# A change to a kernel

A Trainium2 kernel in raw Bass. Each change is traced through the code before it is run; then its result is given, and at the end why.

## The inputs

From the reference program:

~~~python
D_MODEL = 2048
BATCH = 1
SEQ = 256
DEPTH = 1
MEM_LEN = 256
XA_HEADS = 4
XA_HEAD_DIM = D_MODEL // XA_HEADS
MIX_WIDTH = D_MODEL
POOL_WIDTH = MIX_WIDTH // 2
POOL_WINDOWS = (2, 4, 8, 16)
POOL_GROUP = POOL_WIDTH // len(POOL_WINDOWS)
DN_HEAD_DIM = 128
DN_WIDTH = MIX_WIDTH - POOL_WIDTH
DN_HEADS = DN_WIDTH // DN_HEAD_DIM
DN_CONV = 4
DN_CHUNK = 64
IN_WIDTH = POOL_WIDTH + 4 * DN_WIDTH + 2 * DN_HEADS
D_FF = 256 * ((8 * D_MODEL // 3 + 255) // 256)
FFN_CONV = 3
EPS = 1e-6
HEAD_DIM = 128
MIX_WIDTH_2 = D_MODEL
NSA_HEADS = MIX_WIDTH_2 // 2 // HEAD_DIM
NSA_KV_GROUPS = 2
NSA_HPG = NSA_HEADS // NSA_KV_GROUPS
MOBA_HEADS = MIX_WIDTH_2 // 2 // HEAD_DIM
CMP_LEN = 32
CMP_STRIDE = 16
CMP_HIDDEN = HEAD_DIM
SEL_LEN = 64
SEL_TOPK = 16
WINDOW = 512
MOBA_BLOCK = 256
MOBA_TOPK = 3
D_FF_2 = 4 * D_MODEL
ROPE_THETA = 10000.0
NSA_Q_CHUNK = 64
MOBA_Q_CHUNK = 16
NSA_Q_W = NSA_HEADS * HEAD_DIM
NSA_KV_W = NSA_KV_GROUPS * HEAD_DIM
NSA_GATE_W = 3 * NSA_HEADS
def setup_inputs(seed=0):
    out = dict(first_inputs(seed))
    for name, value in second_inputs(seed + 1).items():
        if name != "x":
            out[name + "_2"] = value
    return out
def setup_inputs(seed=0):
    import zlib
    import numpy as np
    out = dict(_drawn_inputs(seed))
    spreads = {}
    factors = {'mix_norm_g': 3.356,
     'pool_scale': 4.976,
     'dn_norm_g': 6.804,
     'xa_norm_g': 8.0,
     'mem_norm_g': 8.0,
     'ffn_norm_g': 4.615,
     'ffn_conv_b': 8.0,
     'final_norm_g': 2.804,
     'b_ada_2': 3.421,
     'pre_norm_mix_2': 3.849,
     'post_norm_mix_2': 11.135,
     'cmp_k_pos_2': 8.0,
     'cmp_v_pos_2': 19.36,
     'pre_norm_ffn_2': 3.583,
     'post_norm_ffn_2': 12.682}
    for name, (base, spread) in spreads.items():
        noise = np.random.default_rng([zlib.crc32(name.encode()), seed]).standard_normal(out[name].shape)
        drawn = base * np.exp(spread * noise) if base else spread * noise
        out[name] = __import__('jax').numpy.asarray(drawn.astype(out[name].dtype))
    for name, factor in factors.items():
        out[name] = (out[name] * factor).astype(out[name].dtype)
    return out
~~~

## The kernel

This version passes the check below. Parts that the changes do not touch are left out, as marked.

~~~python
import numpy as np
from contextlib import ExitStack, contextmanager
import concourse.bass as bass
from concourse import mybir
F32 = mybir.dt.float32
F32R = mybir.dt.float32r
ALU = mybir.AluOpType
ACT = mybir.ActivationFunctionType
AX = mybir.AxisListType
P = 128
T = 256
NH = T // P
D = 2048
KT = D // P
EPS = 1e-6
NEG = -1e30
BA = 1024
# ... lines 18 to 28 left out
UK = 4
NSLOT = 4
# ... lines 31 to 39 left out
def constant_table():
    parts, at, n = [], {}, 0
    def put(name, a):
        nonlocal n
        a = np.asarray(a, np.float32).reshape(P, -1)
        at[name] = (n, a.shape[1])
        parts.append(a)
        n += a.shape[1]
    i = np.arange(P)
# ... lines 49 to 66 stand in the diff
           * (np.float32(10000.0) ** (-np.arange(0, P, 2, dtype=np.float32) / P))[None, :])
    put("cos", np.cos(ang).reshape(NH, P, 64).transpose(1, 0, 2))
    put("sin", np.sin(ang).reshape(NH, P, 64).transpose(1, 0, 2))
    t = np.arange(T)
# ... lines 71 to 76 stand in the diff
    m = []
    for w in (2, 4, 8, 16):
        b = ((t[:, None] <= t[None, :]) & (t[:, None] > t[None, :] - w)).astype(np.float32)
# ... lines 80 to 123 left out
def program(nc, A, out):
    PH = plan()
    order = list(PH.values())
    with ExitStack() as ctx:
        sems = {}
        def S(name):
            if name not in sems:
                sems[name] = ctx.enter_context(nc.semaphore(name))
            return sems[name]
        def fixed(name, shape, dt=F32):
            return ctx.enter_context(nc.sbuf_tensor(name, shape, dt))
# ... lines 135 to 163 left out
        flat = fixed("flat", [P, 1024])
        fbx = [flat[:, 512 * i:512 * i + 512] for i in range(2)]
# ... lines 166 to 171 stand in the diff
            return at + (ring0 - at) % 4096
# ... lines 173 to 181 left out
        GP = ctx.enter_context(nc.psum_tensor("GP", [P, 4, 512], F32))
        TA = ctx.enter_context(nc.psum_tensor("TA", [P, 1024], F32))
        TB = ctx.enter_context(nc.psum_tensor("TB", [P, 1024], F32))
        def C(name, lo=0, n=None):
            a, w = CAT[name]
            return cst[:, a + lo:a + (w if n is None else lo + n)]
# ... lines 188 to 195 left out
        ident = C("ident")
        def rows(ap, n):
            return ap.unsqueeze(1).broadcast_to([ap.shape[0], n, ap.shape[1]])
        def cols(ap, n):
# ... lines 200 to 205 stand in the diff
            _s[0] += n
            assert _s[0] <= 320
            return small[:, a:a + n]
# ... lines 209 to 214 stand in the diff
        norm_at = ar.at
        rings = [ring[:, i, :].rearrange("p (a b) -> p a b", b=P) for i in range(2 * NRING)]
        flat8 = flat[:, :].rearrange("p (a b) -> p a b", b=P)
        def hd(hf, j):
            return p1[:, hf, QKV + 1024 * j:QKV + 1024 * j + 1024].rearrange("p (a b) -> p a b", b=P)
        SW = [p1[:, h, 0:1024].rearrange("p (a b) -> p a b", b=P) for h in range(2)]
        keys = ("KB", "KBT", "KT", "QT", "DT", "LT", "YY", "TT", "MT", "AA", "SQ")
        late = [ar(f"t{i}", [P, 8, P])[:, :, :] for i in range(8)]
# ... lines 223 to 228 stand in the diff
        cbuf = [ar(f"cbuf{i}", [P, 4, T]) for i in range(3)]; csg = ar("csg", [P, 4, T])
        ar = Arena()
        xn = ar("xn", [P, NH, D])
        memt = ar("memt", [P, NH, D])
        ar = Arena()
# ... lines 234 to 237 left out
        ar = Arena(); ar.at = level(arena0 + 4 * NH * 2 * D)
# ... lines 239 to 243 left out
        ar = Arena(); ar.at = level(arena0)
# ... lines 245 to 248 left out
        ar = Arena()
        xg = ar("xg", [P, NH, D]); fgb = ar("fgb", [P, D]); xn_f = ar("xn_f", [P, NH, D])
        fsums, fsum, fmean, froot, frs = beta, *(s16[0][:, 4 * i:4 * i + 4] for i in range(4))
        ar = Arena()
# ... lines 253 to 260 left out
        pr2 += [ar("pr2c", [P, 4, T])]
# ... lines 262 to 268 stand in the diff
        w1c = ar("w1c", [P, 32, P])
        ar = Arena()
# ... lines 271 to 273 left out
        ar = Arena()
        o3 = ar("o3", [P, NH, D]); osq = [o2, o3]
        ar.at = level(ar.at)
# ... lines 277 to 281 left out
        def loop(eng, n):
            if n == 1:
                yield 0
            else:
                with eng.Fori(0, n) as i:
                    yield i
        class Chain:
# ... lines 289 to 295 left out
            def loop(self, i, n, per):
                start = self.n
                if n == 1:
                    yield
                    return
                self.reg, self.per = i, per if n > 1 else 0
                yield
                assert self.n - start == per, (self.n - start, per)
                self.n, self.reg, self.per = start + n * per, 0, 0
# ... lines 305 to 481 left out
        def attention_pe(pe, turn, nm_, us, behind={}, ahead={}):
# ... lines 483 to 722 left out
        def _(g):
# ... lines 724 to 736 left out
            g.dma_start(cst[:, 2 * P:], A["const"][:, 2 * P:]).then_inc(S("cst_in"), 16)
            for e in range(2):
                g.wait_ge(S(f"evac{e}"), 2)
            g.dma_start(pmat[:, :, :, :].rearrange("p a b c -> p (a b c)"), A["pool_mats"]).then_inc(S("pool_in"), 16)
            g.dma_start(wpool[:, :, :, :], A["w_pool"]).then_inc(S("pool_in"), 16)
            for n in range(6):
# ... lines 743 to 760 stand in the diff
                    g.tensor_tensor(v3, v3, cols(beta[:, hf * 8:hf * 8 + 8], P), ALU.mult)
                    g.tensor_tensor(KB, KB, cols(ex[hf][:, 0:8], P), ALU.mult).then_inc(S("dn_mul"), 1)
                if lv == 4:
                    for hf in range(NH):
                        k3 = hd(hf, 1)
                        g.tensor_tensor(k3, k3, cols(ex[hf][:, 8:16], P), ALU.mult).then_inc(S("dn_kd"), 1)
# ... lines 767 to 779 left out
                g.tensor_tensor(z3, z3, DN[hf]["LT"], ALU.mult).then_inc(S("dn_z1"), 1)
# ... lines 781 to 786 left out
                g.tensor_tensor(z3, z3, DN[hf]["MT"], ALU.mult).then_inc(S("dn_zo"), 1)
# ... lines 788 to 794 left out
            g.dma_start(memt[:, :, :], A["mem"].rearrange("b (h p) d -> p (b h) d", p=P)).then_inc(S("mem_in"), 16)
            for e in range(2):
                g.wait_ge(S(f"evac{e}"), 1 + PH["ffn1b"].ev1)
            g.dma_start(fgb[:, :], A["final_norm_g"].partition_broadcast(P)).then_inc(S("fgb_in"), 16)
            g.wait_ge(S("norm_lo"), 40)
# ... lines 800 to 806 stand in the diff
                for e in range(2):
# ... lines 808 to 814 left out
        def _(pe):
            def turn(dst, src, n=P):
                return pe.transpose(dst, src, ident[0:n, 0:n] if n != P else ident)
# ... lines 818 to 906 left out
            def unit_of(v):
                return v // 8, v % 8 // 4, v % 4
# ... lines 909 to 963 left out
            product(PH["wi0"], hhi, hlo, None, first=lambda: None, halves=lambda u, s: (S("norm_lo"), 2 * u + s + 1),
                    points={(0, 0, 0): lambda: [raw_turn(0, k) for k in range(4, 8)]})
            for k in range(4):
                product(PH[f"wi{k + 1}"], hhi, hlo, lambda u: (S("norm_lo"), 8),
                        points={divmod(at - 8 * k, 4): fs[0] for at, fs in todo.items() if at // 8 == k})
            def halves(hf):
                if hf:
# ... lines 971 to 977 stand in the diff
            for hf in range(NH):
                for j, m_ in enumerate(("upto", "after", "chunk0", "chunk1")):
                    m = pe.matmul(GP[:, 0, 32 * hf + 8 * j:32 * hf + 8 * j + 8], C(m_), gdec[:, hf * 8:hf * 8 + 8], start=True, stop=True)
                m.then_inc(S("dn_sum"), 1)
            for hf in range(NH):
                KB, B8 = TG[hf], AB[hf][1]
                if hf == 0:
                    pe.wait_ge(S("cv_e"), 5)
# ... lines 986 to 1001 stand in the diff
                m.then_inc(S("dn_t"), 1)
            for hf in range(NH):
                pe.wait_ge(S("dn_dm"), hf + 1)
# ... lines 1005 to 1007 left out
            for hf in range(NH):
                pe.wait_ge(S("dn_tc"), hf + 1)
                pe.wait_ge(S("dn_qn"), hf + 1)
                for h in range(8):
                    m = turn(AB[hf][0][:, h, :], hd(hf, 0)[:, h, :])
                m.then_inc(S("dn_t"), 1)
# ... lines 1014 to 1025 stand in the diff
                pe.wait_ge(S("dn_qd"), hf + 1)
# ... lines 1027 to 1062 stand in the diff
            for hf in range(NH):
                pe.wait_ge(S("dn_mul"), hf + 1)
                for e in range(2):
                    pe.wait_ge(S("lv_u"), 2 * hf + e + 21)
# ... lines 1067 to 1072 left out
            pe.wait_ge(S("dn_kd"), 2)
# ... lines 1074 to 1080 stand in the diff
                    pe.wait_ge(S("dn_uc"), hf + 1)
# ... lines 1082 to 1088 left out
                for e in range(2):
                    if n:
                        pe.wait_ge(S(f"sc_v{e}"), n)
                    if n < 3:
                        if n == 1 and e == 0:
                            pe.wait_ge(S("dn_oc"), 1)
                        for h in range(4 * e, 4 * e + 4):
# ... lines 1096 to 1102 stand in the diff
                    pe.wait_ge(S("dn_y"), hf + 1)
# ... lines 1104 to 1141 left out
            product(PH["xo"], hhi, hlo, lambda u: N("xatt", "lo", (3, 4, 7, 8)[u]), first=lambda: None,
                    points={unit_of(v_): lambda k=k: raw_turn(3, k) for k, v_ in enumerate((6, 7, 10, 11, 14, 15))})
# ... lines 1144 to 1166 left out
            rest = product(PH["ffn1a"], bhi, blo, lambda u: (S("norm_lo"), 24 + 2 * u + 2), ffn1_mid(ba), ffn1_end(ba),
                           points={(0, 0, 1): lambda: (raw_turn(3, 6), raw_turn(3, 7))})
# ... lines 1169 to 1185 left out
            product(PH["w_in2a"], hhi, hlo, None, first=lambda: None, halves=lambda u, s: (S("norm_lo"), 32 + 2 * u + s + 1),
                    points={(0, 0, 0): lambda: (second_turn(0, 6), second_turn(0, 7))})
            def cmp_turn(j):
# ... lines 1189 to 1192 left out
                for g in range(2):
                    for h in range(NH):
                        c = 1024 + 256 * j + P * g
                        m = turn(TA[:, g * T + h * P:g * T + h * P + P], p2[:, h, c:c + P])
                m.then_inc(S("cmp_t"), 1)
# ... lines 1198 to 1209 stand in the diff
                    pe.wait_ge(S("cmp_oc"), 1)
                if j == 0:
                    m = pe.matmul(TB[:, 0:30], w2c[:, 0, :], hid[:, 0:30], start=True, stop=True)
                else:
                    for g in range(2):
                        m = pe.matmul(TB[0:CMP_N, g * P:g * P + P], hid[:, 15 * g:15 * g + 15], w2c[:, 1, :],
                                      start=True, stop=True)
# ... lines 1217 to 1224 stand in the diff
                elif g == 1:
                    pe.wait_ge(S("cmp_oc"), 2)
                else:
                    pe.wait_ge(*N("n2", "c", 1))
                turn_in2(turn, "n2", later[g])
            def block_turn(g):
# ... lines 1231 to 1234 left out
                else:
# ... lines 1236 to 1242 stand in the diff
            for e in range(2):
# ... lines 1244 to 1251 left out
            product(PH["w_oa"], hhi, hlo, lambda u: N("natt", "lo", 8),
                    points={divmod(i + 1, 4): lambda i=i: gate_row(0, i) for i in range(4)})
# ... lines 1254 to 1269 left out
            for s in range(4):
                rest = product(PH[f"up2{s}"], hhi, hlo, lambda u: (S("norm_lo"), 48), up2_turn(s, 0), up2_turn(s, 1),
                               halves=None if s else (lambda u, s: (S("norm_lo"), 40 + 2 * u + s + 1)),
                               points={} if s else {(0, 0, 0): lambda: (second_turn(1, 6), second_turn(1, 7))})
                product(PH[f"down2{s}"], f2hi, f2lo, lambda u: (S("f2_lo"), 4 * s + u + 3), first=rest,
                        points={(0, *divmod(i + 1, 4)): lambda i=i: gate_row(1, i) for i in range(4)} if s == 2 else {})
        @block.scalar
        def _(act):
# ... lines 1278 to 1366 left out
            split_hi(order[0], 0, 1)
# ... lines 1368 to 1378 stand in the diff
                    act.wait_ge(S("pool_y"), i)
                nc.scalar.copy(mixT[:, :, :], v(TB, T)[:, 0:2, :]).then_inc(S("pool_mix"), 1)
# ... lines 1381 to 1413 left out
            phase(PH["wi0"], store(PH["wi0"], p1, scale=0),
                  head={3: [lambda it: (raw_upper(0, 6), raw_upper(0, 7))], 4: [lambda it: raw_square(0, (0,))], 5: [lambda it: (raw_square(0, (1,)), raw_root(0))],
                        7: [lambda it: nc.scalar.activation(csig[:, :], cvec[:, :], ACT.Sigmoid).then_inc(S("csig"), 1)]})
# ... lines 1417 to 1423 left out
            def banks(hf):
                if hf:
# ... lines 1426 to 1437 stand in the diff
                        act.wait_ge(S("dn_t"), hf + 2 * j + 1)
                        if j == 3:
                            act.wait_ge(S("dn_at_mm"), hf + 1)
                        if j == 3:
                            nc.scalar.copy(DN[hf]["KBT"][:, :, 64:128], AB[hf][1][:, :, 0:64])
                            nc.scalar.copy(DN[hf]["QT"][:, :, 0:64], AB[hf][1][:, :, 64:128]).then_inc(S("dn_tc"), 1)
                        else:
                            nc.scalar.copy(DN[hf][("KT", "KBT", "QT")[j]], AB[hf][j % 2]).then_inc(S("dn_tc"), 1)
            def level(lv, turned):
                for hf in range(NH):
# ... lines 1448 to 1457 stand in the diff
            level(0, False)
            with loop(act, 4) as lv:
                level(lv + 1, True)
            for hf in range(NH):
                act.wait_ge(S("dn_uu"), hf + 1)
                nc.scalar.copy(DN[hf]["TT"], AB[hf][0]).then_inc(S("dn_uc"), 1)
                act.wait_ge(S("dn_uw"), hf + 1)
                nc.scalar.copy(DN[hf]["QT"][:, :, 64:128], AB[hf][1][:, :, 64:128])
                nc.scalar.copy(DN[hf]["KBT"][:, :, 0:64], AB[hf][1][:, :, 0:64]).then_inc(S("dn_wc"), 1)
            for hf in range(NH):
                act.wait_ge(S("dn_uw"), hf + 1)
                nc.scalar.activation(DN[hf]["LT"], hd(hf, 3), ACT.Sigmoid).then_inc(S("dn_zs"), 1)
# ... lines 1470 to 1556 left out
            def second_scaled(i, k):
                X, xn, r = seconds[i][0:3]
# ... lines 1559 to 1561 left out
            def second_upper(i, g):
                act.wait_ge(S("norm_f"), 8 * i + g + 1)
                nc.scalar.copy(hhi[:, 2 * g:2 * g + 2, :], fbx[g % 2].rearrange("p (a b) -> p a b", b=T)).then_inc(S("norm_hi"), 1)
            def second_uppers(i):
                second_scaled(i, 1)
                second_scaled(i, 2)
                for g in range(6):
# ... lines 1569 to 1571 left out
                        second_scaled(i, 3)
# ... lines 1573 to 1579 stand in the diff
                nc.scalar.activation(gates.rearrange("p (a b) -> p a b", b=24), p2[:, :, NSA_W - 24:NSA_W], ACT.Sigmoid)\
                    .then_inc(S("gates"), 1)
            def cmp_copy(j):
                act.wait_ge(S("cmp_t"), j + 1)
                if j:
                    act.wait_ge(S("cmp_r"), 1)
                nc.scalar.copy(kTc, v(TA, T)[:, 0:2, :]).then_inc(S("cmp_kt"), 1)
            def cmp_sigmoid(j):
                act.wait_ge(S("cmp_hb"), j + 1)
                nc.scalar.activation(hid[:, 31:61], hid[:, 0:30], ACT.Sigmoid).then_inc(S("cmp_sg"), 1)
            def cmp_out(j):
                act.wait_ge(S("cmp_o"), j + 1)
                if j == 0:
                    nc.scalar.copy(kcT, TB[:, 0:30].rearrange("p (a b) -> p a b", b=15)).then_inc(S("cmp_oc"), 1)
                else:
# ... lines 1595 to 1606 stand in the diff
            hooks[3] = [lambda it: (cmp_sigmoid(1), nsa_gates())]
# ... lines 1608 to 1631 left out
            def joined(*tables):
                out = {}
                for table in tables:
                    for at, fs in table.items():
                        out[at] = out.get(at, []) + fs
                return out
# ... lines 1638 to 1691 left out
        def _(dve):
# ... lines 1693 to 1742 left out
            def phase(q, hooks, peel=False, links=0, last={}, ahead=True, head={}, lead=LEAD):
# ... lines 1744 to 1758 left out
                if not same:
                    both = {at: hooks.get(at, []) + last.get(at, []) for at in hooks.keys() | last.keys()}
# ... lines 1761 to 1797 left out
            raw_lower(0, 5)
# ... lines 1799 to 1807 stand in the diff
                link(TTo(zd, zc, zc, ALU.mult))
                link(nc.vector.tensor_scalar(ze, zd, 1.0 / 19, None, ALU.mult))
                for c in (17, 15, 13, 11, 9, 7, 5, 3):
                    link(nc.vector.scalar_tensor_tensor(ze, ze, 1.0 / c, zd, ALU.add, ALU.mult))
                link(nc.vector.scalar_tensor_tensor(ze, ze, 1.0, zc, ALU.add, ALU.mult))
# ... lines 1813 to 1820 stand in the diff
                    dve.wait_ge(S("cv_a"), g + 1)
# ... lines 1822 to 1828 left out
            def squares(hf, i):
                dve.wait_ge(S("cv_e"), 2 * i + 2)
# ... lines 1831 to 1836 left out
            def decay_rows():
                for hf in range(NH):
                    TTo(TG[hf], rows(C("upto"), 8), cols(gdec[:, hf * 8:hf * 8 + 8], P), ALU.mult).then_inc(S("dn_tg"), 1)
# ... lines 1840 to 1847 left out
# ... lines 1848 to 1854 stand in the diff
                    return [GP[:, 2 * i:2 * i + 2, :].rearrange("p a (h b) -> p (a h) b", b=P) for i in range(2)]
                return v(TA, P), v(TB, P)
            AB = [banks(hf) for hf in range(NH)]
            for hf in range(NH):
# ... lines 1859 to 1865 left out
                TTo(DN[hf]["KB"], k3, cols(beta[:, hf * 8:hf * 8 + 8], P), ALU.mult).then_inc(S("dn_kb"), 1)
# ... lines 1867 to 1900 stand in the diff
            hp, lp = (t[:, 0:8, :].rearrange("p (a f) t -> p f a t", f=2) for t in (hhi, hlo))
            for f in range(2):
                dve.wait_ge(S("pool_hi"), f + 1)
                TTo(lp[:, f, :, :], p1[:, f, 0:1024].rearrange("p (a t) -> p a t", t=T), hp[:, f, :, :].bitcast(F32),
                    ALU.subtract).then_inc(S("pool_lo"), 1)
# ... lines 1906 to 1926 left out
            def out_squares(hf):
                MT, SQ = DN[hf]["MT"], DN[hf]["SQ"]
# ... lines 1929 to 2024 left out
            def second_scale(i):
                X, xn, r = seconds[i][0:3]
# ... lines 2027 to 2039 left out
            def second_lower(i, g):
                dve.wait_ge(S("norm_hi"), 32 + 8 * i + g + 1)
                a = slice(2 * g, 2 * g + 2)
                TTo(hlo[:, a, :], fbx[g % 2].rearrange("p (a b) -> p a b", b=T), hhi[:, a, :].bitcast(F32), ALU.subtract).then_inc(S("norm_lo"), 1)
# ... lines 2044 to 2050 left out
            split_lo(PH["w_in2a"], 0, 1)
# ... lines 2052 to 2058 stand in the diff
                dve.wait_ge(S("cmp_in"), 64)
                if j:
                    dve.wait_ge(S("cmp_hid"), 1)
                for g in range(2):
# ... lines 2063 to 2075 stand in the diff
                return lambda it: f() if it == n else None
# ... lines 2077 to 2195 left out
    arrays, A = {}, {}
# ... lines 2197 to 2199 left out
        A[name] = nc.dram_tensor("in_" + name, a.shape, F32, kind="ExternalInput").ap()
# ... lines 2201 to 2216 left out
    rows = {"gains": [column(n) for n in ("mix_norm_g", "xa_norm_g", "mem_norm_g", "ffn_norm_g", "pre_norm_mix_2", "pre_norm_ffn_2")],
            "post_gain": [column(n) for n in ("post_norm_mix_2", "post_norm_ffn_2")],
            "conv_w": [np.asarray(inputs["dn_conv_w"]).reshape(4, 24, P).transpose(2, 1, 0).reshape(P, 96)],
            "ffn_w": [ffn.transpose(2, 1, 0).reshape(P, -1)], "pool_s": [column("pool_scale")], "b_ada": [column("b_ada_2")],
            "cvec": [column("c_2")], "dtb": [across("dn_dt_bias")], "ea": [across("dn_a_log")], "ngb": [across("dn_norm_g")]}
# ... lines 2222 to 2232 left out
~~~

## The check

Each version is built for the chip and then run in the instruction-level simulator with its race detector on. The run must end, and the outputs must be finite and agree with the reference within bounds. A version can fail by a data race, a semaphore race, a deadlock, NaN or inf, wrong values, a read of memory that it has not written, or a refusal by the build. The simulator fills memory that was never written with NaN and refuses most reads of bytes that still belong to an earlier tile. The race detector takes semaphore waits and drains, with what follows from them, as order. Queue order serves between TensorE's matmuls and transposes, except in the row-tile case below; on another engine it does not order a compute instruction's write after an earlier compute instruction's read, whatever the distance. It also counts as data races, when nothing orders them, two engines on one PSUM bank and 32-partition quadrant, reads included; two matmuls from different row tiles of one tiling mode into one bank and quadrant; and two Pool instructions in which different Q7 cores both read or both write the same 16 partitions, the cores being counted from each operand's start partition. A wait on an engine's compute instruction covers its earlier compute instructions. Most reads of SBUF or PSUM bytes last written under another tensor's name are refused, padding included.

## Change 1, to the kernel above

~~~diff
--- before.py
+++ after.py
@@ -49,18 +49,17 @@
     same = (i[:, None] // 64) == (i[None, :] // 64)
     put("ident", np.eye(P))
     put("ones", np.ones((P, P)))
-    put("negones", -np.ones((P, P)))
     put("upto", same & (i[:, None] <= i[None, :]))
     put("after", same & (i[:, None] > i[None, :]))
     put("chunk0", np.repeat((i < 64)[:, None], P, 1))
     put("chunk1", np.repeat((i >= 64)[:, None], P, 1))
-    put("chunk_mask", np.where(same & (i[:, None] <= i[None, :]), 0.0, NEG))
-    put("strict", same & (i[:, None] < i[None, :]))
+    r, c = i[:, None] % 64, np.arange(64)[None, :]
+    put("chunk_ident", r == c)
+    put("chunk_mask", np.where(r <= c, 0.0, NEG))
     levels = []
     for s in range(6):
         b = 1 << s
-        levels.append((i[:, None] // (2 * b) == i[None, :] // (2 * b))
-                      & (i[:, None] % (2 * b) < b) & (i[None, :] % (2 * b) >= b))
+        levels.append((r // (2 * b) == c // (2 * b)) & (r % (2 * b) < b) & (c % (2 * b) >= b))
     put("levels", np.stack(levels, 1))
     put("causal", np.where(i[None, :] <= i[:, None], 0.0, NEG))
     ang = (np.arange(T, dtype=np.float32)[:, None]
@@ -71,6 +70,7 @@
     ok = (np.arange(CMP_N) * 16 + 31)[None, :] <= t[:, None]
     put("cmp_mask", np.where(ok, 0.0, NEG).reshape(NH, P, CMP_N).transpose(1, 0, 2))
     put("cmp_valid", ok.any(1).reshape(NH, P).T)
+    put("fold", (i[:, None] % 32) == np.arange(32)[None, :])
     return np.concatenate(parts, 1), at
 def pooling_table():
     t = np.arange(T)
@@ -166,6 +166,7 @@
         kTc = flat[:, 0:512].rearrange("p (a b) -> p a b", b=T)
         kcT = flat[:, 512:512 + 2 * CMP_N].rearrange("p (a b) -> p a b", b=CMP_N)
         vc = flat[0:CMP_N, 640:896].rearrange("p (a b) -> p a b", b=P)
+        hparts = flat[:, 896:1024]
         arena0 = ((nc.sbuf_base + 31) // 32) * 32
         arena_end = nc.sbuf_usable_end
         def level(at):
@@ -200,6 +201,12 @@
             return ap.unsqueeze(2).broadcast_to([ap.shape[0], ap.shape[1], n])
         def v(ps, b):
             return ps[:, :].rearrange("p (a b) -> p a b", b=b)
+        def chunk(c):
+            return slice(64 * c, 64 * c + 64)
+        def first_bank(ab):
+            return ab[:, 0:4, :].rearrange("p a b -> p (a b)").rearrange("p (a b) -> p a b", b=64)
+        def part_bank(ab, e):
+            return ab[:, 4 * e:4 * e + 2, :].rearrange("p a b -> p (a b)").rearrange("p (a b) -> p a b", b=64)
         _s = [0]
         def sm(n):
             a = _s[0]
@@ -209,6 +216,7 @@
         beta = sm(16); gdec = sm(16); zab = sm(32); za = zab[:, 0:16]; zb = zab[:, 16:32]; zc = sm(16); zd = sm(16); ze = sm(16)
         dtb = table("dtb"); ea = table("ea"); ex = [sm(32), zab]; gates = sm(48)
         s16 = [sm(16), zc]; m16 = [sm(16), zd]; r16 = [sm(16), ze]; i16 = [sm(16), gates[:, 0:16]]
+        gcum = sm(16)
         mx = [sm(4), sm(4)]; nm = [sm(4), sm(4)]; sme = [sm(4), sm(4)]; rc = [sm(4), sm(4)]
         ar = Arena()
         p1 = ar("p1", [P, NH, IN_W])
@@ -223,6 +231,9 @@
         DN = [dict(zip(keys, rings + [flat8, rings[2], hd(0, 0)])),
               dict(zip(keys, late[0:7] + [hd(1, 0), late[7], late[2], late[2]]))]
         TG = [DN[0]["MT"], DN[1]["KBT"]]
+        def packed(ap, half=0):
+            return ap.rearrange("p a b -> p (a b)")[:, 512 * half:512 * half + 512].rearrange("p (a b) -> p a b", b=64)
+        DC = [{k: packed(d[k]) for k in ("DT", "LT", "YY", "TT", "MT")} | {"AA": packed(d["MT"], 1), "M1": packed(d["LT"], 1)} for d in DN]
         ar = Arena(); ar.at = norm_at
         pmat = ar("pmat", [P, 4, NH, T]); wpool = ar("wpool", [P, 4, 2, T])
         mixT = ar("mixT", [P, 2, T])
@@ -262,7 +273,7 @@
         ar.at = cmp_at
         posT = ar("posT", [P, 2, 32]); w2c = ar("w2c", [P, 2, P]); hid = ar("hid", [P, 62])
         ar = Arena(); ar.at = scr2
-        rc1 = ar("rc1", [P, 32, 31])
+        rc1 = ar("rc1", [P, 32, 32])
         rp = [ar(f"rp{i}", [P, 8, 64]) for i in range(4)]
         assert ar.at <= scr2 + 4 * 3 * 1024
         ar = Arena(); ar.at = scr2 - 16384
@@ -743,18 +754,32 @@
                 g.wait_ge(S("cv_s"), n + 1)
                 cb = cbuf[n % 3][:, :, :]
                 g.tensor_tensor(cb, cb, csg[:, :, :], ALU.mult).then_inc(S("cv_m"), 1)
-            def joined(hf, e, level):
+            for hf in range(NH):
+                g.wait_ge(S("dn_gc"), 1)
+                g.tensor_tensor(DC[hf]["DT"], rows(C("chunk_mask"), 8), cols(gcum[:, 8 * hf:8 * hf + 8], 64), ALU.subtract).then_inc(S("dn_fill"), 1)
+            def joined(hf, e, level, to):
                 a = slice(4 * e, 4 * e + 4)
-                g.tensor_tensor(DN[hf]["MT"][:, a, :], DN[hf]["LT"][:, a, :], rows(level, 4), ALU.mult).then_inc(S("lv_m"), 1)
+                g.tensor_tensor(to[:, a, :], DC[hf]["LT"][:, a, :], rows(level, 4), ALU.mult).then_inc(S("lv_m"), 1)
             for hf in range(NH):
                 g.wait_ge(S("dn_lt"), hf + 1)
                 for e in range(2):
-                    joined(hf, e, C("levels", 0, P))
-            for lv in range(1, 6):
+                    joined(hf, e, C("levels", 0, 64), DC[hf]["MT"])
+            for hf in range(NH):
+                for e in range(2):
+                    joined(hf, e, C("levels", 64, 64), DC[hf]["M1"])
+            for hf in range(NH):
+                g.wait_ge(S("dn_at"), hf + 1)
+                for c in range(2):
+                    m = g.memset(DN[hf]["AA"][chunk(c), :, chunk(1 - c)], 0.0)
+                m.then_inc(S("dn_fill"), 1)
+            for lv in range(2, 6):
                 for hf in range(NH):
                     for e in range(2):
-                        g.wait_ge(*((S("lv_ac"), 2 * hf + e + 1) if lv == 1 else (S("lv_y"), 4 * (lv - 2) + 2 * hf + e + 1)))
-                        joined(hf, e, C("levels", lv * P, P))
+                        if lv == 2:
+                            g.wait_ge(S("lv_ac"), 2 * hf + e + 1)
+                        else:
+                            g.wait_ge(S("lv_y"), 4 * (lv - 2) + 2 * hf + e + 1)
+                        joined(hf, e, C("levels", 64 * lv, 64), DC[hf]["MT"])
                 if 2 <= lv <= 3:
                     hf = lv - 2
                     v3, KB = hd(hf, 2), DN[hf]["KB"]
@@ -800,7 +825,7 @@
             for dst, name in ((posT[:, 0, :], "cmp_k_pos_2"), (posT[:, 1, :], "cmp_v_pos_2"),
                               (w2c[:, 0, :], "cmp_k_w2_2"), (w2c[:, 1, :], "cmp_v_w2_2")):
                 g.dma_start(dst, A[name]).then_inc(S("cmp_in"), 16)
-            g.dma_start(w1c[:, :, :], A["cmp_k_w1_2"]).then_inc(S("w1_in0"), 16)
+            g.dma_start(w1c[:, :, :], A["cmp_k_w1_2"]).then_inc(S("w1_in"), 16)
             for n, (phase, its, parts) in enumerate((("w_in2a", 3, [(KV0, 2)]),
                                                      ("w_in2a", 3, [(KV0 + 512, 2), (KV0 + 1024, 2), (0, 8)]),
                                                      ("w_in2b", 1, [(QM0, 8)]), ("w_in2b", 2, [(QM0 + 1024, 8)]))):
@@ -971,7 +996,7 @@
                     return [GP[:, 2 * i:2 * i + 2, :].rearrange("p a (h b) -> p (a h) b", b=P) for i in range(2)]
                 return v(TA, P), v(TB, P)
             AB = [halves(hf) for hf in range(NH)]
-            pe.wait_ge(S("gp_g"), 1)
+            pe.wait_ge(S("gp_dve"), 2)
             pe.wait_ge(S("cst_in"), 16)
             conv_back(5)
             pe.wait_ge(S("evac0"), 1 + PH["wi4"].ev1)
@@ -986,16 +1011,15 @@
                 else:
                     pe.wait_ge(S("evac1"), 1 + PH["wi4"].ev1)
                 pe.wait_ge(S("dn_tg"), hf + 1)
-                for b in range(2):
-                    pe.matmul(B8[:, 4 * b:4 * b + 4, :].rearrange("p a b -> p (a b)"), C("ones"),
-                              KB[:, 4 * b:4 * b + 4, :].rearrange("p a b -> p (a b)"),
-                              start=True, stop=False, skip_group_check=True)
-                    for h in range(4 * b, 4 * b + 4):
-                        m = pe.matmul(B8[:, h, :], KB[:, h, :], C("negones"), start=False, stop=(h % 4 == 3),
-                                      skip_group_check=True)
+                for c in range(2):
+                    m = pe.matmul(first_bank(B8)[chunk(c)], C("ones", 0, 64), KB[:, :, chunk(c)], start=True, stop=True)
                 m.then_inc(S("dn_diff"), 1)
             for hf in range(NH):
-                pe.wait_ge(*((S("dn_ex"), 2) if hf else (S("cv_e"), 6)))
+                if hf:
+                    pe.wait_ge(S("dn_ex"), 2)
+                    pe.wait_ge(S("dn_gc"), 1)
+                else:
+                    pe.wait_ge(S("cv_e"), 6)
                 pe.wait_ge(S("dn_kb"), hf + 1)
                 for h in range(8):
                     m = turn(AB[hf][0][:, h, :], hd(hf, 1)[:, h, :])
@@ -1014,12 +1038,16 @@
             for hf in range(NH):
                 pe.wait_ge(S("dn_tc"), hf + 3)
                 for h in range(8):
-                    m = pe.matmul(AB[hf][1][:, h, :], DN[hf]["KT"][:, h, :], DN[hf]["KBT"][:, h, :], start=True, stop=True)
+                    for c in range(2):
+                        m = pe.matmul(first_bank(AB[hf][1])[chunk(c), h, :], DN[hf]["KT"][:, h, chunk(c)], DN[hf]["KBT"][:, h, chunk(c)],
+                                      start=True, stop=True)
                 m.then_inc(S("dn_lt_mm"), 1)
             for hf in range(NH):
                 pe.wait_ge(S("dn_tc"), hf + 5)
                 for h in range(8):
-                    m = pe.matmul(AB[hf][0][:, h, :], DN[hf]["KT"][:, h, :], DN[hf]["QT"][:, h, :], start=True, stop=True)
+                    for c in range(2):
+                        m = pe.matmul(first_bank(AB[hf][0])[chunk(c), h, :], DN[hf]["KT"][:, h, chunk(c)], DN[hf]["QT"][:, h, chunk(c)],
+                                      start=True, stop=True)
                 m.then_inc(S("dn_at_mm"), 1)
             for hf in range(NH):
                 pe.wait_ge(S("dn_lt"), hf + 1)
@@ -1027,36 +1055,35 @@
                 for h in range(8):
                     m = turn(AB[hf][1][:, h, :], hd(hf, 0)[:, h, :])
                 m.then_inc(S("dn_t"), 1)
+            def chunks(to, e, l, r):
+                for h in range(4):
+                    for c in range(2):
+                        m = pe.matmul(part_bank(to, e)[chunk(c), h, :], l[chunk(c), 4 * e + h, :],
+                                      ident[chunk(c), chunk(c)] if r is None else r[chunk(c), 4 * e + h, :], start=True, stop=True)
+                return m
             for hf in range(NH):
                 pe.wait_ge(S("dn_tc"), hf + 7)
                 for e in range(2):
                     pe.wait_ge(S("lv_m"), 2 * hf + e + 1)
-                    for h in range(4 * e, 4 * e + 4):
-                        m = turn(AB[hf][1][:, h, :], DN[hf]["MT"][:, h, :])
-                    m.then_inc(S("lv_z"), 1)
-            def level(lv, turned, last):
+                    chunks(AB[hf][1], e, DC[hf]["MT"], None).then_inc(S("lv_z"), 1)
+            def level(lv, turned, last, masked="MT"):
                 for hf in range(NH):
+                    d = DC[hf]
                     for e in range(2):
                         pe.wait_ge(S("lv_m"), lv * 4 + (2 * hf + e + 5))
                         pe.wait_ge(S("lv_u"), lv * 4 + (2 * hf + e + 1))
-                        for h in range(4 * e, 4 * e + 4):
-                            m = pe.matmul(AB[hf][0][:, h, :], DN[hf]["MT"][:, h, :], DN[hf]["TT"][:, h, :], start=True, stop=True)
-                        m.then_inc(S("lv_y"), 1)
+                        chunks(AB[hf][0], e, d[masked], d["TT"]).then_inc(S("lv_y"), 1)
                         if turned:
-                            for h in range(4 * e, 4 * e + 4):
-                                m = turn(AB[hf][1][:, h, :], DN[hf]["TT"][:, h, :])
-                            m.then_inc(S("lv_a"), 1)
+                            chunks(AB[hf][1], e, d["TT"], None).then_inc(S("lv_a"), 1)
                 for hf in range(NH):
-                    YY, AA = DN[hf]["YY"], DN[hf]["AA"]
+                    d = DC[hf]
                     for e in range(2):
                         pe.wait_ge(S("lv_yc"), lv * 4 + (2 * hf + e + 1))
                         pe.wait_ge(S("lv_ac"), lv * 4 + (2 * hf + e + 1))
-                        for h in range(4 * e, 4 * e + 4):
-                            l, r = (YY, AA) if last else (AA, YY)
-                            m = pe.matmul(AB[hf][0][:, h, :], l[:, h, :], r[:, h, :], start=True, stop=True)
-                        m.then_inc(S("lv_z"), 1)
+                        l, r = (d["YY"], d["AA"]) if last else (d["AA"], d["YY"])
+                        chunks(AB[hf][0], e, l, r).then_inc(S("lv_z"), 1)
             pe.wait_ge(S("dn_at"), 2)
-            level(0, False, False)
+            level(0, False, False, "M1")
             with loop(pe, 3) as lv:
                 level(lv + 1, True, False)
             level(4, True, True)
@@ -1074,7 +1101,7 @@
             for n in range(4):
                 hf, c = divmod(n, 2)
                 r = slice(64 * c, 64 * c + 64)
-                DT, WQ = DN[hf]["DT"], DN[hf][("KBT", "QT")[c]]
+                DT, WQ = DC[hf]["DT"], DN[hf][("KBT", "QT")[c]]
                 both, other, r2 = AB[hf][c], AB[hf][1 - c], slice(64 - 64 * c, 128 - 64 * c)
                 V, ST, k3 = DN[hf]["YY" if n else "TT"], SW[(n + 1) % 2], hd(hf, 1)
                 if c == 0:
@@ -1096,7 +1123,7 @@
                             m = pe.matmul(other[:, h, :], k3[r, h, :], V[r, h, :], start=True, stop=True)
                         m.then_inc(S(f"sc_s{e}"), 1)
                 for h in range(8):
-                    m = pe.matmul(both[r2, h, :], DT[r, h, r], V[r, h, :], start=(n == 0), stop=True, skip_group_check=True)
+                    m = pe.matmul(both[r2, h, :], DT[r, h, :], V[r, h, :], start=(n == 0), stop=True, skip_group_check=True)
                 m.then_inc(S("sc_o"), 1)
             def dn_turn():
                 for hf in range(NH):
@@ -1198,12 +1225,16 @@
             def cmp_first(j, part):
                 if part == 0:
                     pe.wait_ge(S("cmp_r"), j + 1)
-                    pe.wait_ge(S(f"w1_in{j}"), 16)
+                    pe.wait_ge(S("w1_in"), 16 * j + 16)
                     pe.wait_ge(S("cmp_in"), 64)
-                for l in range(8 * part, 8 * part + 8):
-                    m = pe.matmul(TA[:, 512:543], w1c[:, l, :], rc1[:, l, :], start=(l == 0), stop=(l == 31))
-                if part == 3:
+                for l in range(16 * part, 16 * part + 16):
+                    c = l % 4
+                    m = pe.matmul(TA[32 * c:32 * c + 32, 512:640], rc1[:, l, :], w1c[:, l, :], start=(l < 4), stop=(l >= 28))
+                if part == 1:
                     m.then_inc(S("cmp_hid"), 1)
+            def cmp_fold(j):
+                pe.wait_ge(S("cmp_hp"), j + 1)
+                pe.matmul(TA[:, 640:672], hparts, C("fold"), start=True, stop=True).then_inc(S("cmp_hid"), 1)
             def cmp_second(j):
                 pe.wait_ge(S("cmp_s"), j + 1)
                 if j:
@@ -1217,8 +1248,8 @@
                 m.then_inc(S("cmp_o"), 1)
             product(PH["w_in2b"], hhi, hlo, lambda u: (S("norm_lo"), 40), first=lambda: None,
                     points={(0, 0, 3): lambda: cmp_turn(0), (1, 0, 2): lambda: (cmp_second(0), cmp_turn(1))}
-                    | {unit_of(5 + part): lambda part=part: cmp_first(0, part) for part in range(4)}
-                    | {unit_of(13 + part): lambda part=part: cmp_first(1, part) for part in range(3)})
+                    | {unit_of(5 + part): lambda part=part: cmp_first(0, part) for part in range(2)} | {unit_of(7): lambda: cmp_fold(0)}
+                    | {unit_of(13 + part): lambda part=part: cmp_first(1, part) for part in range(2)} | {unit_of(15): lambda: cmp_fold(1)})
             def later_turn(g):
                 if g == 0:
                     pe.wait_ge(S("rope_done"), 2)
@@ -1236,7 +1267,7 @@
                     pe.wait_ge(*N("m2", "c", g))
                 turn_in2(turn, "m2", blocks[g])
             product(PH["w_in2c"], hhi, hlo, lambda u: (S("norm_lo"), 40),
-                    points={(0, 0): lambda: cmp_first(1, 3), (0, 2): lambda: (cmp_second(1), later_turn(0)), (1, 0): lambda: later_turn(1), (1, 2): lambda: later_turn(2)})
+                    points={(0, 2): lambda: (cmp_second(1), later_turn(0)), (1, 0): lambda: later_turn(1), (1, 2): lambda: later_turn(2)})
             pe.wait_ge(S("rope_done"), 4)
             block_turn(0)
             block_turn(1)
@@ -1368,11 +1399,11 @@
             raw_upper(0, 4)
             raw_upper(0, 5)
             def gate_inputs():
-                nc.scalar.activation(beta.rearrange("p (a b) -> p a b", b=8), p1[:, :, BA:BA + 8], ACT.Sigmoid).then_inc(S("gp_b"), 1)
+                nc.scalar.activation(beta.rearrange("p (a b) -> p a b", b=8), p1[:, :, BA:BA + 8], ACT.Sigmoid).then_inc(S("gp_act"), 1)
             def gate_exps():
-                act.wait_ge(S("gp_ax"), 1)
+                act.wait_ge(S("gp_dve"), 1)
                 nc.scalar.activation(zc, zb, ACT.Exp, scale=-1.0)
-                nc.scalar.activation(ea, ea, ACT.Exp).then_inc(S("gp_e"), 1)
+                nc.scalar.activation(ea, ea, ACT.Exp).then_inc(S("gp_act"), 1)
             def pool_mean(i):
                 act.wait_ge(S("pool_m"), i + 1)
                 if i:
@@ -1426,12 +1457,13 @@
                     return [GP[:, 2 * i:2 * i + 2, :].rearrange("p a (h b) -> p (a h) b", b=P) for i in range(2)]
                 return v(TA, P), v(TB, P)
             AB = [banks(hf) for hf in range(NH)]
-            for hf in range(NH):
-                act.wait_ge(S("dn_sum"), 2)
+            act.wait_ge(S("dn_sum"), 2)
+            nc.scalar.copy(gcum.rearrange("p (a b) -> p a b", b=8), GP[:, 0, 0:64].rearrange("p (a b) -> p a b", b=32)[:, :, 0:8]).then_inc(S("dn_gc"), 1)
+            for hf in range(NH):
                 nc.scalar.activation(ex[hf], GP[:, 0, 32 * hf:32 * hf + 32], ACT.Exp).then_inc(S("dn_ex"), 1)
             for hf in range(NH):
                 act.wait_ge(S("dn_dm"), hf + 1)
-                nc.scalar.activation(DN[hf]["DT"], DN[hf]["DT"], ACT.Exp).then_inc(S("dn_dt"), 1)
+                nc.scalar.activation(DC[hf]["DT"], DC[hf]["DT"], ACT.Exp).then_inc(S("dn_dt"), 1)
             for step in ((0,), (1,), (2,), (3,)):
                 for hf in range(NH):
                     for j in step:
@@ -1448,10 +1480,10 @@
                     for e in range(2):
                         a = slice(4 * e, 4 * e + 4)
                         act.wait_ge(S("lv_y"), lv * 4 + (2 * hf + e + 1))
-                        nc.scalar.copy(DN[hf]["YY"][:, a, :], AB[hf][0][:, a, :]).then_inc(S("lv_yc"), 1)
+                        nc.scalar.copy(DC[hf]["YY"][:, a, :], part_bank(AB[hf][0], e)).then_inc(S("lv_yc"), 1)
                         if turned:
                             act.wait_ge(S("lv_a"), lv * 4 + (2 * hf + e - 3))
-                            nc.scalar.copy(DN[hf]["AA"][:, a, :], AB[hf][1][:, a, :]).then_inc(S("lv_ac"), 1)
+                            nc.scalar.copy(DC[hf]["AA"][:, a, :], part_bank(AB[hf][1], e)).then_inc(S("lv_ac"), 1)
             hp = hhi[:, 0:8, :].rearrange("p (a f) t -> p f a t", f=2)
             for f in range(2):
                 nc.scalar.copy(hp[:, f, :, :], p1[:, f, 0:1024].rearrange("p (a t) -> p a t", t=T)).then_inc(S("pool_hi"), 1)
@@ -1573,7 +1605,7 @@
                     second_upper(i, g)
             second_uppers(0)
             phase(PH["w_in2a"], store(PH["w_in2a"], p2, lastcol=NSA_W - W2A), head={3: [lambda it: (second_upper(0, 6), second_upper(0, 7))],
-                                                                                         5: [lambda it: act.wait_ge(S("fin_x"), 2)]})
+                                                                                         5: [lambda it: act.wait_ge(S("fin_g"), 3 + 2)]})
             def nsa_gates():
                 for e in range(2):
                     act.wait_ge(S(f"evac{e}"), 1 + PH["w_in2a"].ev1)
@@ -1595,12 +1627,15 @@
                     nc.scalar.copy(vc, TB[0:CMP_N, 0:256].rearrange("p (a b) -> p a b", b=P)).then_inc(S("cmp_oc"), 1)
             def at(n, f):
                 return lambda it: f() if it == n else None
-            def cmp_weights():
-                act.wait_ge(S("cmp_hid"), 1)
-                act.dma_start(w1c[:, :, :], A["cmp_v_w1_2"]).then_inc(S("w1_in1"), 16)
+            def cmp_parts(j):
+                act.wait_ge(S("cmp_hid"), 2 * j + 1)
+                nc.scalar.copy(hparts, TA[:, 512:640]).then_inc(S("cmp_hp"), 1)
+                if j == 0:
+                    act.dma_start(w1c[:, :, :], A["cmp_v_w1_2"]).then_inc(S("w1_in"), 16)
             hooks = store(PH["w_in2b"], p2, base=NSA_W)
             hooks[6] = hooks[6] + [at(0, lambda: cmp_copy(0))]
-            hooks[10] = hooks[10] + [at(0, lambda: (cmp_weights(), cmp_sigmoid(0)))]
+            hooks[9] = [lambda it: cmp_parts(it)]
+            hooks[10] = hooks[10] + [at(0, lambda: cmp_sigmoid(0))]
             hooks[4] = [at(1, lambda: (cmp_out(0), cmp_copy(1)))]
             phase(PH["w_in2b"], hooks, head={0: []})
             hooks = store(PH["w_in2c"], p2, base=NSA_W + 2048)
@@ -1799,9 +1834,9 @@
             def gate_first():
                 dve.wait_ge(S("evac0"), 3)
                 link(TTo(za.rearrange("p (a b) -> p a b", b=8), p1[:, :, BA + 8:BA + 16], rows(dtb, 2), ALU.add))
-                nc.vector.scalar_tensor_tensor(zb, za, -1.0, za, ALU.mult, ALU.max).then_inc(S("gp_ax"), 1)
+                nc.vector.scalar_tensor_tensor(zb, za, -1.0, za, ALU.mult, ALU.max).then_inc(S("gp_dve"), 1)
             def gate_second():
-                dve.wait_ge(S("gp_e"), 1)
+                dve.wait_ge(S("gp_act"), 2)
                 link(nc.vector.tensor_scalar(zd, zc, 2.0, None, ALU.add))
                 link(nc.vector.reciprocal(ze, zd))
                 link(TTo(zc, zc, ze, ALU.mult))
@@ -1813,8 +1848,8 @@
                 link(nc.vector.tensor_scalar(za, za, 0.0, None, ALU.max))
                 link(nc.vector.scalar_tensor_tensor(ze, ze, 2.0, za, ALU.mult, ALU.add))
                 nc.vector.scalar_tensor_tensor(gdec.rearrange("p (a b) -> p a b", b=8), ze.rearrange("p (a b) -> p a b", b=8), -1.0,
-                                               rows(ea, 2), ALU.mult, ALU.mult).then_inc(S("gp_g"), 1)
-                dve.wait_ge(S("gp_g"), 1)
+                                               rows(ea, 2), ALU.mult, ALU.mult).then_inc(S("gp_dve"), 1)
+                dve.wait_ge(S("gp_dve"), 2)
             def conv(g, s):
                 cb = cbuf[g % 3]
                 if s == 1:
@@ -1848,7 +1883,7 @@
             dve.wait_ge(S("csig"), 1)
             link(TTo(csig[:, :], csig[:, :], cvec[:, :], ALU.mult))
             dve.wait_ge(S("cst_in"), 16)
-            dve.wait_ge(S("gp_b"), 1)
+            dve.wait_ge(S("gp_act"), 1)
             decay_rows()
             def banks(hf):
                 if hf:
@@ -1867,34 +1902,42 @@
                 link(nc.vector.tensor_scalar(i16[hf][:, 0:8], i16[hf][:, 0:8], P ** -0.5, None, ALU.mult))
             for hf in range(NH):
                 dve.wait_ge(S("dn_diff"), hf + 1)
-                TTo(DN[hf]["DT"], AB[hf][1], rows(C("chunk_mask"), 8), ALU.add).then_inc(S("dn_dm"), 1)
+                dve.wait_ge(S("dn_fill"), hf + 1)
+                TTo(DC[hf]["DT"], first_bank(AB[hf][1]), DC[hf]["DT"], ALU.add).then_inc(S("dn_dm"), 1)
             for hf in range(NH):
                 q3 = hd(hf, 0)
                 TTo(q3, q3, cols(i16[hf][:, 0:8], P), ALU.mult).then_inc(S("dn_qn"), 1)
             for hf in range(NH):
                 dve.wait_ge(S("dn_dt"), hf + 1)
                 dve.wait_ge(S("dn_lt_mm"), hf + 1)
-                TTo(DN[hf]["LT"], AB[hf][1], DN[hf]["DT"], ALU.mult).then_inc(S("dn_lt"), 1)
+                TTo(DC[hf]["LT"], first_bank(AB[hf][1]), DC[hf]["DT"], ALU.mult).then_inc(S("dn_lt"), 1)
                 q3 = hd(hf, 0)
                 dve.wait_ge(S("dn_ex"), hf + 1)
                 dve.wait_ge(S("dn_t"), hf + 5)
                 TTo(q3, q3, cols(ex[hf][:, 0:8], P), ALU.mult).then_inc(S("dn_qd"), 1)
             for hf in range(NH):
                 dve.wait_ge(S("dn_at_mm"), hf + 1)
-                TTo(DN[hf]["DT"], AB[hf][0], DN[hf]["DT"], ALU.mult).then_inc(S("dn_at"), 1)
+                TTo(DC[hf]["DT"], first_bank(AB[hf][0]), DC[hf]["DT"], ALU.mult).then_inc(S("dn_at"), 1)
             for hf in range(NH):
                 for e in range(2):
                     a = slice(4 * e, 4 * e + 4)
                     dve.wait_ge(S("lv_z"), 2 * hf + e + 1)
-                    TTo(DN[hf]["TT"][:, a, :], rows(ident, 4), AB[hf][1][:, a, :], ALU.subtract).then_inc(S("lv_u"), 1)
-                    TTo(DN[hf]["AA"][:, a, :], rows(ident, 4), DN[hf]["MT"][:, a, :], ALU.subtract).then_inc(S("lv_ac"), 1)
+                    TTo(DC[hf]["TT"][:, a, :], rows(C("chunk_ident"), 4), part_bank(AB[hf][1], e), ALU.subtract).then_inc(S("lv_u"), 1)
+                    TTo(DC[hf]["AA"][:, a, :], rows(C("chunk_ident"), 4), DC[hf]["MT"][:, a, :], ALU.subtract).then_inc(S("lv_ac"), 1)
             def level(lv, which):
                 for hf in range(NH):
-                    X = DN[hf][which]
+                    X = DC[hf][which]
+                    if which == "AA":
+                        dve.wait_ge(S("dn_fill"), NH + hf + 1)
                     for e in range(2):
-                        a = slice(4 * e, 4 * e + 4)
+                        a, z = slice(4 * e, 4 * e + 4), part_bank(AB[hf][0], e)
                         dve.wait_ge(S("lv_z"), lv * 4 + (2 * hf + e + 5))
-                        TTo(X[:, a, :], X[:, a, :], AB[hf][0][:, a, :], ALU.subtract).then_inc(S("lv_u"), 1)
+                        if which == "AA":
+                            for c in range(2):
+                                m = TTo(DN[hf]["AA"][chunk(c), a, chunk(c)], X[chunk(c), a, :], z[chunk(c)], ALU.subtract)
+                        else:
+                            m = TTo(X[:, a, :], X[:, a, :], z, ALU.subtract)
+                        m.then_inc(S("lv_u"), 1)
             with loop(dve, 4) as lv:
                 level(lv, "TT")
             level(4, "AA")
@@ -2052,7 +2095,7 @@
             second_pair(0, 2)
             second_pair(0, 4)
             def final_x(h):
-                nc.vector.tensor_scalar(x[:, h, :], xg[:, h, :], frs[:, h:h + 1], None, ALU.mult).then_inc(S("fin_x"), 1)
+                nc.vector.tensor_scalar(x[:, h, :], xg[:, h, :], frs[:, h:h + 1], None, ALU.mult).then_inc(S("fin_g"), 1)
             phase(PH["w_in2a"], {}, head={3: [lambda it: second_pair(0, 6)], 4: [lambda it: final_x(0)], 5: [lambda it: final_x(1)]})
             def cmp_blocks(j):
                 dve.wait_ge(S("cmp_kt"), j + 1)
@@ -2063,13 +2106,13 @@
                     for half in range(2):
                         src = kTc[:, g, 16 * half:16 * half + 240].rearrange("p (c l) -> p l c", l=16)
                         nc.vector.tensor_copy(rc1[:, 16 * half:16 * half + 16, 15 * g:15 * g + 15], src)
-                nc.vector.tensor_copy(rc1[:, :, 30], posT[:, j, :]).then_inc(S("cmp_r"), 1)
+                nc.vector.tensor_copy(rc1[:, :, 30:32], cols(posT[:, j, :], 2)).then_inc(S("cmp_r"), 1)
             def cmp_silu(j):
-                dve.wait_ge(S("cmp_hid"), j + 1)
+                dve.wait_ge(S("cmp_hid"), 2 * j + 2)
                 if j:
                     dve.wait_ge(S("cmp_o"), 1)
-                link(nc.vector.tensor_copy(hid[:, 30:31], TA[:, 542:543]))
-                nc.vector.tensor_scalar(hid[:, 0:30], TA[:, 512:542], hid[:, 30:31], None, ALU.add).then_inc(S("cmp_hb"), 1)
+                link(nc.vector.tensor_copy(hid[:, 30:31], TA[:, 670:671]))
+                nc.vector.tensor_scalar(hid[:, 0:30], TA[:, 640:670], hid[:, 30:31], None, ALU.add).then_inc(S("cmp_hb"), 1)
                 dve.wait_ge(S("cmp_sg"), j + 1)
                 TTo(hid[:, 0:30], hid[:, 0:30], hid[:, 31:61], ALU.mult).then_inc(S("cmp_s"), 1)
             def at(n, f):
~~~

### Trace

1. The hunks, in order.
- Constants: `negones`, `strict` go; `chunk_mask`, `levels` become 64 wide; `chunk_ident`, `fold` are new.
- `hparts = flat[:, 896:1024]`; views `chunk`, `first_bank`, `part_bank`, `packed`, `DC`; `gcum = sm(16)`; `rc1` [P,32,32].
- Pool: fills `DC["DT"]` (`dn_fill`), masks levels 0 and 1 early (`MT`, `M1`), memsets `DN["AA"]`; `w1_in0/1` merge into `w1_in`.
- PE: `gp_dve`; packed 64×64 matmuls; `chunks`; `cmp_first` in four column tiles; `cmp_fold`.
- ACT: `gp_act`, `gcum` copy (`dn_gc`), packed copies, `fin_g` wait 5, `cmp_parts`.
- DVE: merged semaphores, packed level arithmetic, `cmp_silu` reads `TA[:, 640:671]`.

2. Aliases. From `keys` and `DN`: for hf 0, KB=r0, KBT=r1, KT=r2, QT=r3, DT=r4, LT=r5, YY=r6, TT=r7, MT=flat8, AA=r2, taking eight rings. For hf 1, KB..YY=late0..6, TT=`hd(1,0)`, MT=late7, AA=late2. So `DN["AA"]` shares bytes with KT. `DC["AA"]` is the upper half of MT and `M1` the upper half of LT. `AB[0]` is TA, TB; `AB[1]` is GP banks 0-1 and 2-3.

3. Merged semaphores. `gp_act`: the beta sigmoid gives 1 and `gate_exps` gives 2, both on ACT. `gp_dve`: 1 and 2, both on DVE. `w1_in`: the second DMA is issued after `cmp_hid>=1`, and PE raises that only after `w1_in>=16`, so the two transfers are never in flight together. `fin_g` at 3+2: the other increments and waits on `fin_g` are left out.

4. `dn_fill`. Pool alone increments it: 1 and 2 for the fills, 3 and 4 for the memsets. DVE waits `hf+1` before the DT add and `NH+hf+1` before writing `DN["AA"]`. The memset overwrites KT. It waits `dn_at>=hf+1`, which follows `dn_at_mm`, the last KT read. It is ordered.

5. The DT fill writes r4 and late4 after `dn_gc>=1`. `dn_gc` follows `dn_sum>=2`, which PE raises after `conv_back(5)` and `evac0` of wi4. The ring is the weight buffer of wi4. PE's `dn_sum` increment covers its earlier wi4 matmuls, and these waited for the ring's writers. The `gcum` read of GP bank 0 precedes the `ex` activations on ACT, and PE waits both `dn_ex>=2` and `dn_gc` before writing `AB[1][0]`. Values: out[m,(h,j)] = Σ_k upto[k,64c+j]·g[k,h] = gcum at column j, minus gcum of the row, plus the mask. This matches the old difference.

6. `lv_m` counts. Level 0 gives 1-4, `M1` gives 5-8, lv 2 gives 9-12, lv 5 gives 21-24. PE `level(0)` waits 5-8 and reads `M1`; `level(1)` waits 9-12; `level(4)` waits 21-24. `M1` writes the upper half of LT, while DVE's `dn_lt` writes only the lower half. At lv 2 the write of MT waits `lv_ac>=2hf+e+1`, DVE's read of MT. That DVE instruction follows `lv_z`, so PE's read is covered too. At lv 3 the wait is `lv_y>=5..8`, PE level 1's reads. These counts agree.

7. DVE's first `DC["AA"]` write goes to the upper half of MT. For hf 0 that half holds `TG[0]` heads 4-7, read by PE at `dn_diff`; DVE waited `dn_diff`. ACT's later AA writes follow `lv_a`, which PE raises after its earlier AA reads. No gap here.

8. `dn_lt_mm` and `dn_at_mm`. The operands `KT[:, h, chunk(c)]` span 128 partitions, so there is one row tile. Outputs go to partitions 0-63 or 64-127, two column tiles on different quadrants. Legal.

9. `chunks`. The operands are `l[chunk(c), 4*e+h, :]`, 64 partitions starting at 0 or 64, so c selects a row tile. The output `part_bank(to, e)[chunk(c), h, :]` puts c=0 on quadrants 0-1 and c=1 on quadrants 2-3. `part_bank(ab, 0)` is columns 0-255 (first bank) and `part_bank(ab, 1)` is columns 512-767 (second bank). Do two row tiles of this mode meet in one bank and quadrant? Within `chunks`, row tile 0 always writes quadrants 0-1 and row tile 64 always writes quadrants 2-3. They do not meet.

10. The scan is the next user of 64×64 tiles. `pe.matmul(both[r2, h, :], DT[r, h, :], V[r, h, :])` has K=64 on rows r and M=64 on r2. For c=0 it is row tile 0 into quadrants 2-3 of `AB[hf][0]`. In level 4, `chunks` wrote those quadrants of the same banks from row tile 64, in the same tiling mode. What orders them? PE waits `lv_u>=2hf+e+21` before `dn_uu`. DVE raises those after `lv_z>=21..24`, the last `chunks` into `AB[hf][0]`. For `AB[hf][1]` (c=1, row tile 64 into quadrants 0-1), the last `chunks` writes are the `lv_a` ones, issued before `lv_z` 21. A wait on an engine's compute instruction covers its earlier compute instructions. The order holds through semaphores.

11. Bank sharing within levels. On hf, e: PE writes bank e of `AB[hf][0]` after `lv_u`, ACT reads after `lv_y`, PE rewrites after `lv_yc`, DVE reads after `lv_z`. `AB[hf][1]` bank e is written after `lv_u`, which follows the `lv_z` that waited `lv_ac`. The DVE read `first_bank(AB[hf][0])` at `dn_at` precedes `level(0)` through `pe.wait_ge(dn_at, 2)`. The first `chunks` into `AB[hf][1]` waits `dn_tc>=hf+7`, ACT's last copy.

12. Level 4 on DVE. Each instruction has one PSUM input `z[chunk(c)]` and one SBUF input, on the same partitions as the output. Two instructions per e give one increment, so `lv_u` still ends at 24. The diagonal blocks plus the memset fill all of `DN["AA"]`.

13. `cmp_first`. For l=0..3, `start=True` lands on quadrants 0..3 of TA bank 1. The Trainium skill, PSUM — Partial Sum Buffer, says groups in different quadrants of a bank are independent. Column c sums l≡c mod 4 and stops at l=28..31. `rc1` columns 0-29 hold blocks and 30-31 hold `posT`, all written. `rc1` is 4096 B plus `rp` 8192 B = 12288, equal to the assert's limit of 12288.

14. `cmp_fold`. `cmp_hid` runs 1 (parts), 2 (fold), 3, 4. out[m,n] = Σ_c hparts[32c+n, m], the hidden value by block; column 30 is 670. The PE write to bank 1 waits `cmp_hp`, ACT's read. For j=1, ACT rewrites `hparts` after `cmp_hid>=3`, later than fold 0. `cmp_first(1)` waits `cmp_r>=2`, a DVE increment. `cmp_second(0)` earlier waited `cmp_s>=1`, so DVE's TA reads are covered. `cmp_blocks(1)` rewriting `rc1` waits `cmp_hid>=1`, PE's last read. `hparts` overlaps `fbx[1]`; its DVE readers precede `norm_lo>=40`, which PE waits.

15. Deadlock at the hooks? PE fold is at unit 7 of trip 0 and unit 15, that is unit 7 of trip 1. ACT's `cmp_parts(it)` sits at hook 9. `cmp_sigmoid(0)` at hook 10 served PE's `cmp_second(0)` at unit 10, and `cmp_copy` at hook 6 serves units 3 to 5. The mapping inside `phase` is left out. `at` compares `it == n`, so `it` is a Python integer. The total of `small` is 304 against 320.

16. Weighing. No printed line shows a fault. The riskiest new access is the scan's cross-row-tile write onto banks that `chunks` used, closed by `pe.wait_ge(S("lv_u"), 2*hf+e+21)`. Open points are the `fin_g` count and the hook mapping. A pass is the likeliest outcome, with a race next.

Verdict before the run: it passes the check (chance of passing: 62 in 100).

### Result

The version failed with a data race.

~~~text
RaceCondition: Serialization hazard (Pool instruction with Q7 core 4 writing SBUF partitions 64-79 then Pool instruction with Q7 core 0 writing SBUF partitions 64-79): the earlier instruction is Pool instruction #24 and engine Pool is only synchronized with Pool instructions through #16 when the current instruction issues; two Q7 cores both reading, or both writing, the same 16 SBUF partitions at the same time can corrupt data and hang the Pool engine (seen on trn2 hardware). Make the Pool engine wait for the earlier instruction's completion before it issues the current one.
Earlier instruction:
I-2846 :  PL TensorTensor out=[dt.float32@t5_6_63_set+768:[[1024, 128], [1, 256]]] in=[dt.float32@t5_6_63_set+256:[[1024, 128], [1, 256]], dt.float32@cst_set+960:[[1728, 128], [0, 4], [1, 64]]] op=AluOpType.mult  update:S[lv_m]++1
Current instruction:
I-2849 :  PL Memset out=[dt.float32@ring_set+526336:[[8192, 64], [128, 8], [1, 64]]] mode=Const constant=0  update:S[dn_fill]++1
~~~

## Trying a fix

I-2846 is the multiply into `M1` of half 1, e=1: its offset 768 is the upper half's 512 plus 256, and it starts at partition 0, so core 4 writes partitions 64-79. I-2849 writes at 526336 = 64*8192 + 2*1024, which is half 0's `AA` (ring 2) from partition 64, columns 0-63. Cores count from that start, so core 0 writes 64-79. `g.wait_ge(S("dn_at"), hf + 1)` leaves Pool synchronized only through #16, not #24. The change's `memset` on `chunk(c)` with c=1 caused this. The same slip awaits the full-height `joined` at lv 2, after the memsets. The repair needs matching cores on both sides; clearing all of `AA` from partition 0 gives this without two extra Pool waits, since `KT` is dead and DVE writes the diagonal blocks only after `dn_fill`.

~~~diff
--- before.py
+++ after.py
@@ -770,7 +770,5 @@
             for hf in range(NH):
                 g.wait_ge(S("dn_at"), hf + 1)
-                for c in range(2):
-                    m = g.memset(DN[hf]["AA"][chunk(c), :, chunk(1 - c)], 0.0)
-                m.then_inc(S("dn_fill"), 1)
+                g.memset(DN[hf]["AA"], 0.0).then_inc(S("dn_fill"), 1)
             for lv in range(2, 6):
                 for hf in range(NH):
~~~

With every memset starting at partition 0 over 128 partitions, core k writes the same 16 partitions as in the multiplies before and after. `dn_fill` still reaches 3 and 4. The added bytes, the diagonal blocks, are old `KT`, last read before `dn_at_mm`, and DVE rewrites them after waiting `NH + hf + 1`. The patch adds no space and no wait. The remaining risk is a later fault that this one hid, in the packed levels, the scan or the compression hooks. Chance of passing: 70 in 100.

The patched version stopped with an error in the simulator.

~~~text
RuntimeError: Attempt to update semaphore #144 w1_in but it's being used by a software dma
~~~

### A second try, on top of the first

The first fault is gone and one that it hid now shows: the run no longer reports Pool's cores and reaches an update of `w1_in`. The change merged `w1_in0` and `w1_in1`. Pool starts the first transfer with `g.dma_start(w1c...)`, a software DMA, and the new `cmp_parts` starts the second with `act.dma_start(w1c...)`, a hardware DMA; both increment `w1_in`. The simulator refuses the second kind on a semaphore held by the first, although `cmp_hid` keeps the transfers apart in time. Here each kind gets its own semaphore. Restoring the two names at both producers and in `cmp_first` supplies that, keeping the issuers and their order. PE then waits for 16 on each. The other merged names printed, `gp_act`, `gp_dve` and `fin_g`, show only compute increments.

~~~diff
--- before.py
+++ after.py
@@ -824,5 +824,5 @@
                               (w2c[:, 0, :], "cmp_k_w2_2"), (w2c[:, 1, :], "cmp_v_w2_2")):
                 g.dma_start(dst, A[name]).then_inc(S("cmp_in"), 16)
-            g.dma_start(w1c[:, :, :], A["cmp_k_w1_2"]).then_inc(S("w1_in"), 16)
+            g.dma_start(w1c[:, :, :], A["cmp_k_w1_2"]).then_inc(S("w1_in0"), 16)
             for n, (phase, its, parts) in enumerate((("w_in2a", 3, [(KV0, 2)]),
                                                      ("w_in2a", 3, [(KV0 + 512, 2), (KV0 + 1024, 2), (0, 8)]),
@@ -1224,5 +1224,5 @@
                 if part == 0:
                     pe.wait_ge(S("cmp_r"), j + 1)
-                    pe.wait_ge(S("w1_in"), 16 * j + 16)
+                    pe.wait_ge(S(f"w1_in{j}"), 16)
                     pe.wait_ge(S("cmp_in"), 64)
                 for l in range(16 * part, 16 * part + 16):
@@ -1630,5 +1630,5 @@
                 nc.scalar.copy(hparts, TA[:, 512:640]).then_inc(S("cmp_hp"), 1)
                 if j == 0:
-                    act.dma_start(w1c[:, :, :], A["cmp_v_w1_2"]).then_inc(S("w1_in"), 16)
+                    act.dma_start(w1c[:, :, :], A["cmp_v_w1_2"]).then_inc(S("w1_in1"), 16)
             hooks = store(PH["w_in2b"], p2, base=NSA_W)
             hooks[6] = hooks[6] + [at(0, lambda: cmp_copy(0))]
~~~

Each weight transfer gets a semaphore that only one kind of DMA updates, and the order stays: PE waits 16, reads `w1c`, raises `cmp_hid`, and only then ACT starts the second transfer. One more semaphore is used; the change removed four names and added `dn_fill`, `dn_gc` and `cmp_hp`, so the total returns to the passing kernel's. The stop came at `cmp_parts`, likely past the packed levels and the scan. Open are the second compression half, its hooks and the final values. Chance of passing: 82 in 100.

The patched version passed the check.

The passing run confirms both repairs together: one full-height `memset` and separate `w1_in0` and `w1_in1`. It tested none of the three second-try hunks alone, and the patched version was not run on a chip. Both faults are cured. Given up are the merged semaphore and the half-size clear. The second forecast's "the change removed four names" is right only net of the merged names: by the printed lines seven names went and six came, so one more brings the count back level.

## Why change 1 failed

Two rules decide the case. By the check, Q7 cores are counted from each operand's start partition, so two Pool instructions can conflict over 16 partitions although their bytes differ. The only wait between the masks and the memsets was on `dn_at`, which reaches Pool through DVE's `dn_fill` waits and never through `lv_m`. Before the change, no printed Pool compute line took a partition slice, so in the printed lines cores and partitions matched.

The second rule comes from the simulator's message: a semaphore in use by a software DMA may not be updated by another kind. The message names no instruction; that the update came from `act.dma_start` is read from the two printed issuers, and the passing run agrees with it. The Trainium skill, DMA: Bandwidth & Descriptors, says that a DMA issued from GpSimd gets its descriptors from software and one issued from ACT from hardware. Before the change, `w1_in0` and `w1_in1` kept the kinds apart.

The first message says that harm of its kind was seen on trn2; whether this memset would do it on a chip is not shown here, nor is what the mixed semaphore would do there.

The trace in hindsight. Step 4 went wrong: "It waits `dn_at>=hf+1`, which follows `dn_at_mm`, the last KT read. It is ordered." That holds for the bytes of KT only. The step never looked at the memset's neighbours on Pool. The check's text names the other case, and the printed slice `chunk(c)` starts at 64 for c=1, beside eight 128-partition `joined` writes.

Step 3 missed the second fault. It found rightly that the two `w1_in` transfers are never in flight together, but did not ask which engines issue them: `g.dma_start` and `act.dma_start` stand in the diff.

Step 16's "No printed line shows a fault" is therefore false.

To carry over. When a change adds a Pool compute instruction whose operand starts at another partition than those of other Pool instructions, map cores from each start partition and compare it with every Pool instruction before and after it that no wait separates from it, adjacent or not, even on unrelated tensors. Where different cores would both read or both write the same 16 partitions, a wait or an explicit drain must cover the earlier instruction, or the operands must start at the same partition. When a change merges semaphores, list the engine and the DMA kind behind every increment: a semaphore in use by a Pool DMA may not be updated by an ACT DMA, even when the two never overlap.
